# A change to a kernel

A Trainium2 kernel in Tile. Each change is traced through the code before it is run; then its result is given, and at the end why.

## The inputs

From the reference program:

~~~python
D_MODEL = 1024
BATCH = 1
SEQ = 512
DEPTH = 2
MEM_LEN = 256
HEAD_DIM = 64
N_SB_HEADS = 8
N_FOX_HEADS = 8
N_MEM_HEADS = 4
MEM_HEAD_DIM = 128
SB_W = N_SB_HEADS * HEAD_DIM
FOX_W = N_FOX_HEADS * HEAD_DIM
MEM_W = N_MEM_HEADS * MEM_HEAD_DIM
N_BRANCH = 3
IN_W = 3 * SB_W + 3 * FOX_W + N_FOX_HEADS + MEM_W
D_FF = ((8 * D_MODEL // 3 + 127) // 128) * 128
Q_BLOCK = 128
RMS_EPS = 1e-6
kernel_name = 'hybrid_sb_fox_mem_macaron'
_drawn_inputs = setup_inputs
def setup_inputs(seed: int = 0) -> dict:
    key = jax.random.key(seed)
    ks = jax.random.split(key, 32)
    L = DEPTH
    def w(k, shape, fan_in):
        return jax.random.normal(k, shape, jnp.float32) * (fan_in ** -0.5)
    def gain(k, shape):
        return 1.0 + 0.05 * jax.random.normal(k, shape, jnp.float32)
    return {
        'x': jax.random.normal(ks[0], (BATCH, SEQ, D_MODEL), jnp.float32),
        'mem': jax.random.normal(ks[1], (BATCH, MEM_LEN, D_MODEL), jnp.float32),
        'ffn1_pre_g': gain(ks[2], (L, D_MODEL)),
        'ffn1_post_g': gain(ks[3], (L, D_MODEL)),
        'ffn1_w_gate': w(ks[4], (L, D_MODEL, D_FF), D_MODEL),
        'ffn1_w_up': w(ks[5], (L, D_MODEL, D_FF), D_MODEL),
        'ffn1_w_down': w(ks[6], (L, D_FF, D_MODEL), D_FF),
        'mix_pre_g': gain(ks[7], (L, D_MODEL)),
        'mix_post_g': gain(ks[8], (L, D_MODEL)),
        'w_in': w(ks[9], (L, D_MODEL, IN_W), D_MODEL),
        'b_forget': 2.0 + 0.5 * jax.random.normal(ks[10], (L, N_FOX_HEADS), jnp.float32),
        'mem_norm_g': gain(ks[11], (D_MODEL,)),
        'w_mem_kv': w(ks[12], (L, D_MODEL, 2 * MEM_W), D_MODEL),
        'w_gate': w(ks[13], (L, D_MODEL, N_BRANCH * D_MODEL), D_MODEL),
        'b_gate': 0.02 * jax.random.normal(ks[14], (L, N_BRANCH * D_MODEL), jnp.float32),
        'w_br_sb': w(ks[15], (L, SB_W, D_MODEL), SB_W),
        'w_br_fox': w(ks[16], (L, FOX_W, D_MODEL), FOX_W),
        'w_br_mem': w(ks[17], (L, MEM_W, D_MODEL), MEM_W),
        'w_out': w(ks[18], (L, D_MODEL, D_MODEL), D_MODEL),
        'ffn2_pre_g': gain(ks[19], (L, D_MODEL)),
        'ffn2_post_g': gain(ks[20], (L, D_MODEL)),
        'ffn2_w_gate': w(ks[21], (L, D_MODEL, D_FF), D_MODEL),
        'ffn2_w_up': w(ks[22], (L, D_MODEL, D_FF), D_MODEL),
        'ffn2_w_down': w(ks[23], (L, D_FF, D_MODEL), D_FF),
    }
def setup_inputs(seed=0):
    import zlib
    import numpy as np
    out = dict(_drawn_inputs(seed))
    spreads = {}
    factors = {'mem_norm_g': 5.854, 'b_gate': 7.169}
    for name, (base, spread) in spreads.items():
        noise = np.random.default_rng([zlib.crc32(name.encode()), seed]).standard_normal(out[name].shape)
        drawn = base * np.exp(spread * noise) if base else spread * noise
        out[name] = __import__('jax').numpy.asarray(drawn.astype(out[name].dtype))
    for name, factor in factors.items():
        out[name] = (out[name] * factor).astype(out[name].dtype)
    return out
~~~

## The kernel

This version passes the check below. Parts that the changes do not touch are left out, as marked.

~~~python
import itertools
from contextlib import ExitStack, contextmanager
import concourse.bass as bass
import concourse.tile as tile
from concourse import mybir
from concourse.masks import make_identity
from concourse._compat import with_exitstack
F32 = mybir.dt.float32
F32R = mybir.dt.float32r
BF16 = mybir.dt.bfloat16
AF = mybir.ActivationFunctionType
ALU = mybir.AluOpType
AX = mybir.AxisListType
PSUM = bass.MemoryType.PSUM
P = 128
# ... lines 16 to 45 left out
):
    nc = tc.nc
    _, S, D = x.shape
    M = mem.shape[1]
    L = w_in.shape[0]
    NT = S // P
    ND = D // P
    MT = M // P
# ... lines 54 to 58 left out
    NF = 22
    FC = 8
    NC = 2
# ... lines 62 to 65 left out
    sb = ctx.enter_context(tc.tile_pool(name="sb", bufs=1))
# ... lines 67 to 79 left out
        return sb.tile([P, S], F32, tag="f32t", bufs=5, name=name)
    BUFS = {"u": 2, "v": 6, "q": 2, "k": 2, "o": 8, "tri": 2, "raw": 2, "rs": 1, "cs": 1, "wh": 4, "wl": 4, "f": 4}
    def stile(shape, tag, name, dt=F32R):
        return sb.tile(shape, dt, tag=tag, bufs=BUFS[tag], name=name)
    def blk(tag, name):
        return stile([P, 2, S], tag, name)
    def pbank(tag, name):
        return ps.tile([P, S], F32, tag=tag, bufs=4, name=name)
# ... lines 88 to 91 left out
    def vectors():
# ... lines 93 to 127 left out
        at = next(k for k in reversed(range(len(traced))) if traced[k] is mark or traced[k].name == mark.name) + 1
# ... lines 129 to 136 left out
    HALVES = (slice(0, S // 2), slice(S // 2, S))
    FULL = slice(0, S)
    def split(h_ap, l_ap, src, scale=None, later=False):
        if scale is None:
            both = [nc.scalar.copy(h_ap, src)]
            make = lambda: nc.vector.tensor_tensor(l_ap, src, h_ap.bitcast(F32), ALU.subtract)
        else:
            both = [nc.scalar.activation(h_ap, src, AF.Copy, scale=scale)]
            make = lambda: nc.vector.scalar_tensor_tensor(l_ap, src, scale, h_ap.bitcast(F32), ALU.mult, ALU.subtract)
        if later:
            return make
        both.append(make())
        if Q.pinned:
            for ins in both:
                tc.keep_in_program_order(ins)
# ... lines 152 to 155 left out
    def sigmoid_neg(t, z, bias):
        log1p_exp(t, z, bias=bias)
        nc.vector.scalar_tensor_tensor(t, z, bias, t, ALU.add, ALU.max)
        nc.scalar.activation(t, t, AF.Exp, scale=-1.0)
    def mm3(pt, lh, ll, rh, rl, start, stop, free=False):
        nc.tensor.matmul(pt, lh, rh, start=start, stop=False, skip_group_check=free)
        nc.tensor.matmul(pt, lh, rl, start=False, stop=False, skip_group_check=free)
        nc.tensor.matmul(pt, ll, rh, start=False, stop=stop, skip_group_check=free)
    def gemm(pt, units, m, act, ks=None):
        last = sum(un.nk for un in units) - 1
        for un in units:
            for k in range(un.nk):
                kk = un.k0 + k
                if ks is not None and kk not in ks:
                    continue
                c = slice(m * P, (m + 1) * P)
                ah, al = act(kk)
                mm3(pt, un.h[:, k, c], un.l[:, k, c], ah, al, kk == 0, kk == last)
                yield 3 * pt.shape[1] * PE_US
    def quad_act(ts):
        return lambda k, c=FULL: (ts[k // 4][:, k % 4, 0, c], ts[k // 4][:, k % 4, 1, c])
    def list_act(ts):
        return lambda k, c=FULL: (ts[k][:, 0, c], ts[k][:, 1, c])
    PE_US = 1 / 2370.0
    class Unit:
        def __init__(self, src, k0, nk, c0, ncol, name, scale=None):
            self.tags, self.place = ("wh", "wl"), "raw"
            self.src, self.k0, self.nk, self.c0, self.ncol, self.name, self.scale = src, k0, nk, c0, ncol, name, scale
# ... lines 184 to 195 stand in the diff
        def load(self):
            if self.h is not None:
                return
            self.fetch()
            self.split_from(self.raw[:])
# ... lines 201 to 208 stand in the diff
            if isinstance(self.tags, str):
                both = stile([P, 2] + shape[1:], self.tags, "w_" + self.name)
                self.h, self.l = both[:, 0], both[:, 1]
            else:
                self.h = stile(shape, self.tags[0], "wh_" + self.name)[:]
# ... lines 214 to 227 stand in the diff
                                     .rearrange("(k p) c -> p k c", p=P))
        def fetch(self):
            if self.fetched:
# ... lines 231 to 270 stand in the diff
        def get(self, *key):
            if key not in self.got:
                self.got[key] = self.make(*key)
# ... lines 274 to 285 stand in the diff
            self.jobs.append((units, run, ready))
            return len(self.jobs)
        def step(self, limit):
            while True:
                if self.gen is None:
                    if self.at >= limit:
                        return None
                    units, run, ready = self.jobs[self.at]
                    if ready is not None and not ready():
# ... lines 295 to 299 left out
                    self.gen = run()
                for us_ in self.gen:
                    self.since += us_
                    return us_
                self.gen = None
                self.at += 1
                self.since = 0.0
        def load_ahead(self, n=AHEAD):
            ahead, i = 0, self.at + 1
            while i < len(self.jobs) and ahead < n:
                for un in self.jobs[i][0]:
# ... lines 311 to 314 left out
        def load_next(self, n):
            for units, _, _ in self.jobs[self.at + 1:]:
                for un in units:
                    if un.h is None:
                        if n == 0:
                            return
                        un.load()
                        n -= 1
        def fetch_ahead(self):
# ... lines 324 to 332 stand in the diff
        def past(self, n, us_, limit):
            self.until(n)
            while self.at == n and self.since < us_ and self.step(limit) is not None:
                pass
        def spawn(self, chain):
            self.chains.append([self.t, chain])
        def weave(self, chain, limit, must=0):
            self.chains, self.t = [], 0.0
            if chain is not None:
                self.spawn(chain)
            while self.chains or self.at < must:
                c = min(self.chains, key=lambda c: c[0]) if self.chains else None
                if c is not None and c[0] <= self.t:
                    kind, us_ = next(c[1], (None, 0.0))
                    if kind is None:
                        self.chains.remove(c)
                    elif kind == "pe":
                        self.t += us_
                    else:
                        c[0] = self.t + us_
                    continue
                dt = self.step(limit)
                if dt is not None:
                    self.t += dt
                else:
                    assert self.chains or self.at >= must
                    self.t = max([self.t] + [min(c[0] for c in self.chains)] if self.chains else [self.t])
    Q = Queue()
    hT = []
    hsave = nc.dram_tensor("hsave", (NT, P, D), F32, kind="Internal").ap()
    HF = (slice(0, S), slice(S, D))
    FULL_D = slice(0, D)
    def new_h(name):
        hT[:] = [stile([P, D], "o", f"h{name}_{t}", F32) for t in range(NT)]
    assert D == 32 * 32
    RS = -16.0
    def rstd(st, a, b=None):
        s, m, y, w = st[:, a:a + 1], st[:, 3:4], st[:, 4:5], st[:, 5:6]
        if b is None:
            nc.scalar.activation(y, s, AF.Ln, bias=eps_t[:])
            nc.vector.tensor_scalar(m, s, D * EPS, None, ALU.add)
        else:
            nc.vector.tensor_scalar(m, s, st[:, b:b + 1], D * EPS, ALU.add, ALU.add)
            nc.scalar.activation(y, m, AF.Ln)
        nc.scalar.activation(y, y, AF.Exp, scale=-0.5)
# ... lines 378 to 380 left out
    class Sub:
        def __init__(self, name, g_post, g_pre, half, tag, slack=0.0):
            self.slack = slack
            self.name, self.g_post, self.g_pre, self.half, self.tag = name, g_post, g_pre, half, tag
            self.done, self.us = set(), []
        def ready(self, tiles):
            return lambda: self.done.issuperset(tiles)
        def begin(self):
            self.fs = [stile([P, D], "f", f"f{self.name}_{t}", F32) for t in range(NT)]
        def gains(self, quick=False):
            if quick:
                ones, rows = tmp("ones")[0:1, 0:P], [tmp(f"grow{hf}")[0:1] for hf in range(2)]
# ... lines 393 to 404 left out
            self.sf, self.sh = ([sb.tile([P, 6], F32, tag="ns" + x, bufs=NT, name=f"n{x}{self.name}_{t}")
                                 for t in range(NT)] for x in "fh")
        def squared(self, src, st, a, junk):
            nc.scalar.activation(junk, src, AF.Square, accum_out=st[:, a:a + 1])
        def scaled(self, dst, src, hf):
            c = RS * (0.5 if self.half else 1.0)
            nc.vector.scalar_tensor_tensor(dst, src, c, self.gp[:, HF[hf]], ALU.mult, ALU.mult)
        def alloc(self):
            if not self.us:
                self.us = [stile([P, 4, 2, S], "u", f"us_{self.name}_{i}") for i in range(2)]
# ... lines 415 to 418 left out
        def residual(self, t):
            r = rstd(self.sf[t], 0, 1)
            f, h = self.fs[t], hT[t]
            if self.g_pre is None:
                for c in HF:
                    nc.vector.scalar_tensor_tensor(h[:, c], f[:, c], r, h[:, c], ALU.mult, ALU.add)
                    nc.sync.dma_start(out[0, t * P:(t + 1) * P, c], h[:, c])
            else:
                nc.vector.scalar_tensor_tensor(h[:], f[:], r, h[:], ALU.mult, ALU.add)
                self.squared(h[:], self.sh[t], 0, f[:])
        def normed(self, t, parts=(FULL_D,)):
            r = rstd(self.sh[t], 0)
            for c in parts:
                nc.vector.scalar_tensor_tensor(self.fs[t][:, c], hT[t][:, c], r, self.gq[:, c], ALU.mult, ALU.mult)
        def turned(self, t):
            self.alloc()
            ts_ = slice(t * P, (t + 1) * P)
            for hf in range(2):
                pt = pbank("z", f"ut{self.name}_{t}_{hf}")
# ... lines 438 to 440 left out
                split(self.us[hf][:, :, 0, ts_], self.us[hf][:, :, 1, ts_],
                      pt[:].rearrange("p (e q) -> p e q", e=4), scale=RS)
            self.done.add(t)
        def chain(self, t):
            self.residual(t)
            if self.g_pre is not None:
                yield ("wait", W_H)
                self.normed(t)
                yield ("wait", W_U[t] + self.slack)
# ... lines 450 to 471 stand in the diff
        def halved(f, ug, uu, half):
            if half == 0:
                st["p"] = [pbank("mm", f"p{x}{name}_{f + m}") for x in "gu" for m in range(2)]
            else:
                Q.hold, Q.pinned = False, True
                Q.load_ahead()
                Q.pinned = False
            c = HALVES[half]
            for uns, pts in ((ug, st["p"][:2]), (uu, st["p"][2:])):
                for low in (False, True):
                    for un in uns:
                        for k, (m, pt) in itertools.product(range(un.nk), enumerate(pts)):
                            kk, cols = un.k0 + k, slice(m * P, (m + 1) * P)
                            wh, wl = un.h[:, k, cols], un.l[:, k, cols]
                            ah, al = act(kk, c)
                            if low:
                                nc.tensor.matmul(pt[:, c], wh, al, start=False, stop=False, skip_group_check=True)
                                nc.tensor.matmul(pt[:, c], wl, ah, start=False, stop=kk == ND - 1, skip_group_check=True)
                            else:
                                nc.tensor.matmul(pt[:, c], wh, ah, start=kk == 0, stop=False, skip_group_check=True)
                            yield (1 + low) * S // 2 * PE_US
# ... lines 493 to 507 stand in the diff
                nc.vector.tensor_tensor(f, f, pt, ALU.add)
                return f
            s = tmp(f"f{name}_{t}")
            nc.vector.tensor_tensor(s[:], f, pt, ALU.add)
            return s[:]
        def first_factor(ci, n):
            a = lambda i, j: hr[2 * ci + j][:, :, HALVES[i]]
            nm = f"{name}_{ci}_{n}"
            h, l = (stile([P, FC // 2, S // 2], "v", f"a{x}{nm}")[:] for x in "hl")
            if n == 2:
                st["s", ci] = stile([P, FC // 2, S // 2], "v", f"as{nm}", F32)[:]
            s = st.get(("s", ci))
            if n == 2:
                nc.vector.tensor_tensor(s, a(1, 0), a(1, 1), ALU.add)
            elif n == 3:
                nc.vector.tensor_tensor(s, s, a(0, 0), ALU.subtract)
            elif n == 4:
                nc.vector.tensor_tensor(s, a(0, 1), s, ALU.subtract)
# ... lines 526 to 537 stand in the diff
            if n in (0, 1, 2):
                st["b", SUM[n]] = [pbank("z", f"pd{name}_{ci}_{n}_{e}") for e in range(2)]
            pts = st["b", SUM[n]]
            h, l = st["a", ci, n]
            opens, ends = n in (0, 1, 2), n in (1, 4, 6)
            for un in uns:
                for k in range(un.nk):
                    kk = un.k0 + k
                    for e in range(2):
                        c = slice(e * P, (e + 1) * P)
                        mm3(pts[e][:], h[:, kk, c], l[:, kk, c], un.h[:, k], un.l[:, k], opens and kk == 0,
                            ends and kk == FC // 2 - 1, free=True)
                        yield 3 * S * PE_US
            i, hf = TO[n]
            for e in range(2):
                f = dst.fs[2 * i + e][:, HF[hf]]
                if ci == 0 and n in (0, 2, 3, 6):
                    nc.scalar.copy(f, pts[e][:])
# ... lines 556 to 603 stand in the diff
        def tiles(uns, hf, ts, done=None):
            pts = [pbank("mm", f"p{name}_{hf}_{t}") for t in ts]
            for un in uns:
                for k in range(un.nk):
                    kk = un.k0 + k
                    for t, pt in zip(ts, pts):
                        ah, al = act(kk, slice(t * P, (t + 1) * P))
                        mm3(pt[:], ah, al, un.h[:, k], un.l[:, k], kk == 0, kk == ktiles - 1)
                        yield 3 * S * PE_US
                if done is not None:
                    done()
            last = len(ts) == 1
            for t, src in [(t, emit(t, hf, pt[:], last)) for t, pt in zip(ts, pts)]:
                dst.result(t, hf, src)
        def late(uns, hf, t):
            Q.hold = True
            ends = t == NT - 1 and not marks["next"][0]
            yield from tiles(uns, hf, (t,), (lambda: Q.load_next(1)) if ends else None)
            Q.spawn(dst.chain(t))
            if ends:
                Q.hold = False
        uns = [[Unit(w, k, 2, hf * S, S, f"{name}_{i}_{k}") for k in range(0, ktiles, 2)] for i, hf in enumerate((0, 1, 0))]
        def first():
            for un in uns[1] + marks["next"][0]:
                un.load()
            if before is not None:
                before()
            dst.gains()
            yield from tiles(uns[0], 0, PAIRS[0])
        def second():
            again = iter(uns[2])
            yield from tiles(uns[1], 1, PAIRS[1], lambda: next(again).load())
        Q.add(uns[0], first)
        marks["next"] = [], []
        marks["late"] = Q.add([], lambda: iter(()))
        for t in PAIRS[0]:
            Q.add(uns[1] if t == 0 else [], lambda t=t: late(uns[1], 1, t))
        Q.add(marks["next"][0], second)
        for t in PAIRS[1]:
            marks["end"] = Q.add(uns[2] if t == 2 else marks["next"][1], lambda t=t: late(uns[2], 0, t))
    mem_rstd = cst.tile([P, MT, 2], F32, name="mem_rstd")
    def mem_norm(l, mn):
        mn[:] = [stile([P, ND, M], "tri", f"mn{l}_{i}") for i in range(2)]
        raws = []
        for t in range(MT):
            raw = stile([P, D], "v", f"mraw{l}_{t}", F32)
            nc.sync.dma_start(raw[:], mem[0, t * P:(t + 1) * P, :])
            if l == 0:
                ss = mem_rstd[:, t]
                nc.scalar.activation(mn[t][:, 0:D // M], raw[:].rearrange("p (a b) -> p a b", b=M), AF.Square,
                                     accum_out=ss[:, 0:1])
                nc.vector.tensor_scalar(ss[:, 0:1], ss[:, 0:1], 1.0 / D, EPS, ALU.mult, ALU.add)
                nc.scalar.activation(ss[:, 1:2], ss[:, 0:1], AF.Ln)
                nc.scalar.activation(ss[:, 1:2], ss[:, 1:2], AF.Exp, scale=-0.5)
                nc.vector.tensor_scalar(ss[:, 0:1], ss[:, 0:1], ss[:, 1:2], None, ALU.mult)
                nc.vector.tensor_scalar(ss[:, 0:1], ss[:, 0:1], ss[:, 1:2], None, ALU.mult)
                nc.vector.tensor_scalar(ss[:, 0:1], ss[:, 0:1], -0.5, 1.5, ALU.mult, ALU.add)
                nc.vector.tensor_scalar(ss[:, 1:2], ss[:, 1:2], ss[:, 0:1], None, ALU.mult)
            nc.vector.tensor_scalar(raw[:], raw[:], mem_rstd[:, t, 1:2], None, ALU.mult)
            raws.append(raw)
        yield 0.0
        for i in range(ND // 2):
            pt = pbank("z", f"mt{l}_{i}")
            for j in range(2):
                for t in range(MT):
                    nc.tensor.transpose(pt[:, j * M + t * P:j * M + (t + 1) * P],
                                        raws[t][:, (2 * i + j) * P:(2 * i + j + 1) * P], ident[:])
            for j in range(2):
                d = 2 * i + j
                src = pt[:, j * M:(j + 1) * M]
                nc.scalar.activation(mn[0][:, d], src, AF.Copy, scale=memg[:, d:d + 1])
                nc.vector.scalar_tensor_tensor(mn[1][:, d], src, memg[:, d:d + 1],
                                               mn[0][:, d].bitcast(F32), ALU.mult, ALU.subtract)
            yield 0.45
    def mem_kv(l, mn, ks, vs):
# ... lines 679 to 686 left out
        def values(c, un):
            vt = stile([P, 2, MT, 256], "v", f"mv{l}_{c}")
            pt = yield from vproj(un, mact, range(MT), f"pmv{l}_{c}")
            split(vt[:, 0].rearrange("p t c -> p (t c)"), vt[:, 1].rearrange("p t c -> p (t c)"), pt[:])
            vs.append(vt)
# ... lines 692 to 694 left out
        un = [wpair(w_mem_kv[l], ND, 512 + c * 256, f"mv{l}_{c}") for c in range(2)]
        Q.add(un[0], lambda: values(0, un[0]))
        return lambda: Q.add(un[1], lambda: values(1, un[1]))
    def vproj(units, act, tiles, name):
        pt = pbank("mm", name)
        for i, t in enumerate(tiles):
            o = pt[:, i * 256:(i + 1) * 256]
            ts_ = slice(t * P, (t + 1) * P)
            for un in units:
                for k in range(un.nk):
                    ah, al = act(un.k0 + k)
                    first = i == 0 and un.k0 + k == 0
# ... lines 707 to 712 left out
        t = stile([P, 1 + 2 * TRIW // P, P], "tri", name)
        nc.gpsimd.memset(t[:, 0].bitcast(F32), 0.0)
        return t
    def tri_part(t, part, kt, lo=0):
# ... lines 717 to 721 left out
        r, rl, _ = HEAD_ROWS[j]
# ... lines 723 to 732 left out
    def transposed(ptile, name):
        tri = tri_tile("pt" + name)
# ... lines 735 to 740 left out
    def stick_head(q, k, vts, pj, j, ot, name):
# ... lines 742 to 746 left out
        for i in reversed(range(NT)):
# ... lines 748 to 759 left out
            back = t[:, w - 1::-1]
# ... lines 761 to 772 left out
        r, ro, _ = HEAD_ROWS[j]
# ... lines 774 to 780 left out
    def fox_head(q, k, vts, pj, j, qk, ot, name, ahead):
# ... lines 782 to 794 left out
            st = sb.tile([P, 2], F32, tag="st", bufs=8, name=f"st{name}_{i}")
# ... lines 796 to 803 left out
        tri = transposed(ptile, name)
# ... lines 805 to 809 left out
    def mem_head(q, ks, vs, hd, ot, name, begun):
        scale = P ** -0.5
        pts = []
        for i2 in range(NT // 2):
            pz = pbank("z", f"z{name}_{i2}")
            for e in range(2):
                i = 2 * i2 + e
                qs = slice(i * P, (i + 1) * P)
                kk = ks[hd // 2]
# ... lines 819 to 836 left out
        tri = stile([P, 2, MT * S], "tri", "pt" + name)
# ... lines 838 to 869 left out
        cs = stile([P, S], "cs", f"cs{l}")
# ... lines 871 to 875 left out
    def mixing(l, src, ks, vs, rest, dst):
        act = lambda k, c=FULL: quad_act(src.us)(k, c)
        st, marks = {}, {}
# ... lines 879 to 886 left out
        def v_gates(br, c, un):
            st["fl"] = sb.tile([P, NT, NH], F32, tag="fl", bufs=1, name=f"fl{l}")
            for t in range(NT):
# ... lines 890 to 893 left out
                for un1 in un:
                    for k in range(un1.nk):
                        kk = un1.k0 + k
# ... lines 897 to 909 left out
        def proj(key, un, scale):
            nm = f"{key[0]}{l}_{key[1]}_{key[2]}"
# ... lines 912 to 943 left out
        def merge(br, w_br, dp, apart=False):
            ug = wpair(w_gate[l], ND, br * D + dp * 256, f"wg{l}_{br}_{dp}", scale=-1.0)
            ub = wpair(w_br[l], NP, dp * 256, f"wb{l}_{br}_{dp}")
            gate = {}
            def sigmoid(m):
                d = 2 * dp + m
                nm = f"{l}_{br}_{d}"
                pg = pbank("mm", "pg" + nm)
# ... lines 952 to 954 left out
            def run():
# ... lines 956 to 958 left out
                for m in range(2):
                    d = 2 * dp + m
                    nm = f"{l}_{br}_{d}"
# ... lines 962 to 989 left out
        marks[heads[0]] = len(Q.jobs)
        for i, (br, _) in enumerate(heads):
# ... lines 992 to 1008 left out
        down(w_out[l], ND, lambda k, c=FULL: list_act(st["ms"])(k, c), lambda t, hf, pt, last: pt, f"wo{l}", dst, marks, reload)
        def run():
# ... lines 1011 to 1014 left out
            def mems():
# ... lines 1016 to 1019 left out
                def part(g):
                    for kind, us_ in g:
                        yield (kind, us_)
                        if kind == "wait":
                            return
                gen = head(0)
                yield from part(gen)
                for i in range(NMH):
# ... lines 1028 to 1030 left out
                    for kind, us_ in gen:
                        if kind == "wait" and i + 1 == NMH:
# ... lines 1033 to 1036 left out
                    gen = following
# ... lines 1038 to 1067 left out
    subs = [Sub("x", None, (0, 0), False, "k")]
# ... lines 1069 to 1073 left out
        for _ in range(n):
            tc.keep_in_program_order(nc.tensor.matmul(wps[:], wsb[:, 0:P], wsb[:, 0:S], start=True, stop=True))
    def begin():
        sub = subs[0]
        new_h("x")
        Q.hold = True
# ... lines 1080 to 1083 left out
        ug = Q.jobs[0][0]
        for un in ug[2:]:
            un.place = "v"
        for un in ug[:2]:
            un.fetch()
        nc.sync.dma_start(hT[2][:], x[0, 2 * P:3 * P, :])
        for un in ug[2:]:
# ... lines 1091 to 1095 left out
        def turn(t, hf):
# ... lines 1097 to 1101 left out
            lows[t, hf] = split(sub.us[hf][:, :, 0, ts_], sub.us[hf][:, :, 1, ts_],
                                pt[:].rearrange("p (e q) -> p e q", e=4), scale=RS, later=True)
        def stats(t):
            sub.squared(hT[t][:], sub.sh[t], 0, sub.fs[t][:])
            return rstd(sub.sh[t], 0)
        def scaled(t, hf, r):
            nc.vector.scalar_tensor_tensor(sub.fs[t][:, HF[hf]], hT[t][:, HF[hf]], r, sub.spread[hf][:], ALU.mult, ALU.mult)
        with in_order(nc.scalar, nc.vector):
# ... lines 1110 to 1116 left out
            low0 = ug[0].split_from(ug[0].raw[:], later=True)
# ... lines 1118 to 1121 left out
            low1 = ug[1].split_from(ug[1].raw[:], later=True)
# ... lines 1123 to 1125 left out
            ug[0].loaded()
# ... lines 1127 to 1129 left out
            ug[1].loaded()
# ... lines 1131 to 1133 left out
            for un in ug[2:]:
                un.load()
            for pt, c in zip(sub.spread, HF):
                nc.scalar.copy(sub.gq[:, c], pt[:])
            sub.squared(hT[3][:], sub.sh[3], 0, sub.fs[3][:])
            sub.normed(3)
        sub.done.update((0, 1))
        for t, us_ in ((2, 6.5), (3, 3.2)):
# ... lines 1142 to 1147 stand in the diff
    wps, wsb = pbank("z", "warm"), tmp("warm").bitcast(BF16)
    nc.vector.memset(wsb[:, 0:S], 0.0)
    mc = None
# ... lines 1151 to 1157 stand in the diff
            Q.weave(begin(), ma["first"])
            more_constants()
        else:
            for part, units in zip(mc["next"], (ma["early"][:2], ma["early"][2:])):
                part.extend(units)
# ... lines 1163 to 1169 stand in the diff
    boundary(mc, mc["end"], mc["end"])
_INS = ['x', 'mem', 'ffn1_pre_g', 'ffn1_post_g', 'ffn1_w_gate', 'ffn1_w_up', 'ffn1_w_down',
        'mix_pre_g', 'mix_post_g', 'w_in', 'b_forget', 'mem_norm_g', 'w_mem_kv', 'w_gate', 'b_gate',
        'w_br_sb', 'w_br_fox', 'w_br_mem', 'w_out',
        'ffn2_pre_g', 'ffn2_post_g', 'ffn2_w_gate', 'ffn2_w_up', 'ffn2_w_down']
def kernel(**inputs):
    import numpy as _np
    import concourse.bacc as _bacc
# ... lines 1178 to 1180 left out
    for name in _INS:
        a = _np.ascontiguousarray(inputs[name])
        arrays[f"in_{name}_dram"] = a
        args.append(nc.dram_tensor(f"in_{name}_dram", a.shape, mybir.dt.from_np(a.dtype), kind="ExternalInput").ap())
    args.append(nc.dram_tensor("out_0_dram", (1, 512, 1024), F32, kind="ExternalOutput").ap())
# ... lines 1186 to 1189 left out
~~~

## The check

Each version is built for the chip and then run in the instruction-level simulator with its race detector on. The run must end, and the outputs must be finite and agree with the reference within bounds. A version can fail by a data race, a semaphore race, a deadlock, NaN or inf, wrong values, a read of memory that it has not written, or a refusal by the build. The simulator fills memory that was never written with NaN and refuses most reads of bytes that still belong to an earlier tile. Tile gives a tile its slot at its first write; tiles of one tag take their slots in the order in which the code first writes them, while other ready work may be reordered; a deadlock over slots is found when the kernel is built.

## Change 1, to the kernel above

~~~diff
--- before.py
+++ after.py
@@ -184,12 +184,10 @@
             self.h = self.raw = None
         def waits(self):
             return self.raw is None and self.h is None
-        def ring(self):
-            return self.place == "raw"
         def fetch(self):
             if not self.waits():
                 return
-            Q.fetched += self.ring()
+            Q.took(self.place, 1)
             self.raw = stile([P, self.nk, self.ncol], self.place, "raw_" + self.name, F32)
             nc.sync.dma_start(self.raw[:], self.src[self.k0 * P:(self.k0 + self.nk) * P, self.c0:self.c0 + self.ncol]
                               .rearrange("(k p) c -> p k c", p=P))
@@ -201,8 +199,7 @@
             self.loaded()
         def loaded(self):
             self.raw = None
-            if self.ring():
-                Q.fetched -= 1
+            Q.took(self.place, -1)
             Q.fetch_ahead()
         def split_from(self, raw, **how):
             shape = [P, self.nk, self.ncol]
@@ -214,14 +211,12 @@
                 self.l = stile(shape, self.tags[1], "wl_" + self.name)[:]
             return split(self.h, self.l, raw, scale=self.scale, **how)
     class BlockUnit(Unit):
-        BLOCKS = ((0, 0), (1, 0), (0, 0), None, None, (0, 1), (1, 0))
-        def __init__(self, n, src, rows, k0, nk, ncol, keep, name):
+        BLOCKS = ((0, 0), (1, 0), (0, 0), (1, 1), (1, 1), (0, 0), (1, 0))
+        def __init__(self, n, src, rows, k0, nk, ncol, keep, name, place="raw"):
             super().__init__(src, k0, nk, 0, ncol, name)
-            self.n, self.rows, self.keep, self.fetched = n, rows, keep, False
+            self.n, self.rows, self.keep, self.fetched, self.place = n, rows, keep, False, place
         def waits(self):
             return not self.fetched
-        def ring(self):
-            return self.BLOCKS[self.n] is not None
         def block(self, dst, b):
             r = (b[0] * self.rows + self.k0) * P
             return nc.sync.dma_start(dst, self.src[r:r + self.nk * P, b[1] * self.ncol:(b[1] + 1) * self.ncol]
@@ -231,40 +226,22 @@
                 return
             self.fetched = True
             if self.n == 2:
-                tc.keep_in_program_order(self.block(self.keep.get(0, self.k0), (0, 1)))
-            if self.n == 3:
-                tc.keep_in_program_order(self.block(self.keep.get(1, self.k0), (1, 1)))
-            if self.ring():
-                Q.fetched += 1
-                self.raw = stile([P, self.nk, self.ncol], "raw", "raw_" + self.name, F32)
-                self.block(self.raw[:], self.BLOCKS[self.n])
+                tc.keep_in_program_order(self.block(self.keep.get(self.k0), (0, 1)))
+            Q.took(self.place, 1)
+            self.raw = stile([P, self.nk, self.ncol], self.place, "raw_" + self.name, F32)
+            self.block(self.raw[:], self.BLOCKS[self.n])
         def load(self):
             if self.h is not None:
                 return
             self.fetch()
-            t = self.keep.get(0, self.k0) if self.n >= 2 else None
-            b = self.keep.get(1, self.k0) if self.n >= 3 else None
-            if self.n < 2:
-                src = self.raw[:]
-            elif self.n == 2:
-                nc.vector.tensor_tensor(t, t, self.raw[:], ALU.subtract)
-                src = t
-            elif self.n == 3:
-                nc.vector.tensor_tensor(t, b, t, ALU.subtract)
-                src = t
-            elif self.n == 4:
-                src = b
-            elif self.n == 5:
-                nc.vector.tensor_tensor(b, b, self.raw[:], ALU.subtract)
-                src = b
-            else:
-                nc.vector.tensor_tensor(t, t, self.raw[:], ALU.subtract)
-                src = t
+            src = raw = self.raw[:]
+            if self.n in (2, 3, 5, 6):
+                t = self.keep.get(self.k0)
+                src = raw if self.n == 5 else t
+                a, b = (t, raw) if self.n in (2, 5) else (raw, t)
+                nc.vector.tensor_tensor(src, a, b, ALU.subtract)
             self.split_from(src)
-            if self.ring():
-                self.raw = None
-                Q.fetched -= 1
-            Q.fetch_ahead()
+            self.loaded()
     class Keep:
         def __init__(self, make):
             self.make, self.got = make, {}
@@ -274,12 +251,13 @@
             return self.got[key]
     def wpair(src, ktiles, c0, name, scale=None):
         return [Unit(src, k, min(4, ktiles - k), c0, 256, f"{name}_{k}", scale) for k in range(0, ktiles, 4)]
+    RINGS = {"raw": BUFS["raw"], "o": 0}
     class Queue:
         AHEAD = 4
         def __init__(self):
             self.jobs, self.at, self.gen, self.hold = [], 0, None, False
             self.chains, self.t = [], 0.0
-            self.fetched = 0
+            self.fetched = {place: 0 for place in RINGS}
             self.pinned = False
             self.since = 0.0
         def add(self, units, run, ready=None):
@@ -324,9 +302,12 @@
             for units, _, _ in self.jobs[self.at:]:
                 for un in units:
                     if un.waits():
-                        if un.ring() and self.fetched == BUFS["raw"]:
+                        if un.place in RINGS and self.fetched[un.place] == RINGS[un.place]:
                             return
                         un.fetch()
+        def took(self, place, n):
+            if place in RINGS:
+                self.fetched[place] += n
         def until(self, n):
             while self.at < n and self.step(n) is not None:
                 pass
@@ -450,22 +431,29 @@
                 self.turned(t)
                 yield ("pe", 0.9)
     W_H, W_U = 4.8, (8.0, 7.0, 6.5, 6.5)
-    def ffn(l, src, wg, wu, wd, dst, name, spare, aside=None):
+    NG = 2
+    ORDER = (0, 2, 1, 3, 4, 5, 6)
+    SUM = (0, 1, 2, 0, 2, 0, 0)
+    TO = ((0, 0), (0, 0), (1, 1), (0, 1), (0, 1), (1, 1), (1, 0))
+    park = [nc.dram_tensor(f"park{i}", (NT, P, D), F32, kind="Internal").ap() for i in range(2 * L)]
+    def ffn(l, src, wg, wu, wd, dst, name, spare, parked, plan, aside=None):
         hid, st = {}, {}
         hr = {}
+        f0 = NC * FC
         tags = ["q"] * 2 + ["o"] * 4
         act = lambda k, c=FULL: quad_act(src.us)(k, c)
+        def hidden_rows(i):
+            if i not in hr:
+                hr[i] = stile([P, FC // 2, S], ("k", "tri")[i // 2], f"hr{name}_{i}", F32)
+            return hr[i]
         def hidden(f, pg, pu):
             s = tmp(f"s{name}_{f}")
             nc.scalar.activation(s[:], pg[:], AF.Silu)
-            if f < NC * FC:
-                i = 2 * f // FC
-                if f % (FC // 2) == 0:
-                    hr[i] = stile([P, FC // 2, S], ("k", "tri")[f // FC], f"hr{name}_{i}", F32)
-                nc.vector.tensor_tensor(hr[i][:, f % (FC // 2)], pu[:], s[:], ALU.mult)
+            if f < f0:
+                nc.vector.tensor_tensor(hidden_rows(2 * f // FC)[:, f % (FC // 2)], pu[:], s[:], ALU.mult)
                 return
             nc.vector.tensor_tensor(s[:], pu[:], s[:], ALU.mult)
-            hid[f] = blk(tags[f - NC * FC], f"hid{name}_{f}")
+            hid[f] = blk(tags[f - f0], f"hid{name}_{f}")
             split(hid[f][:, 0], hid[f][:, 1], s[:])
             if f == NF - 1:
                 tc.keep_in_program_order(nc.scalar.preload_act_table_set("natural_log_exp_and_others"))
@@ -493,15 +481,125 @@
             if half == 1:
                 for m in range(2):
                     hidden(f + m, st["p"][m], st["p"][2 + m])
-        def gates(f, ug):
-            st[f] = [pbank("mm", f"pg{name}_{f + m}") for m in range(2)]
-            for m in range(2):
+                leave()
+        def leave():
+            if parked is not None:
+                for t in range(NT):
+                    nc.sync.dma_start(parked[t], hT[t][:])
+            RINGS["o"] = 2
+            Q.fetch_ahead()
+        def back():
+            new_h(f"f{name}")
+            for t in range(NT):
+                if parked is not None:
+                    nc.sync.dma_start(hT[t][:], parked[t])
+                else:
+                    nc.sync.dma_start(hT[t][:], x[0, t * P:(t + 1) * P, :])
+        def gates(f, ug, ms=range(2)):
+            if ms[0] == 0:
+                st[f] = [pbank("mm", f"pg{name}_{f + m}") for m in range(2)]
+            for m in ms:
                 yield from gemm(st[f][m][:], ug, m, act)
-        def ups(f, uu):
-            for m in range(2):
+        def ups(f, uu, ms=range(2)):
+            for m in ms:
                 pu = pbank("mm", f"pu{name}_{f + m}")
                 yield from gemm(pu[:], uu, m, act)
                 hidden(f + m, st[f][m], pu)
+        def block(i, j, part):
+            return src.us[j][:, :, part, HALVES[i]]
+        def sums():
+            whole = lambda nm: stile([P, 4, S // 2], "f", nm + name, F32)[:]
+            tt = nc.vector.tensor_tensor
+            def fp32(i, j):
+                t = whole(f"x{i}{j}")
+                tt(t, block(i, j, 0).bitcast(F32), block(i, j, 1).bitcast(F32), ALU.add)
+                return t
+            def pair(n, t):
+                h, l = (stile([P, 4, S // 2], "o" if n == 4 else "v", f"u{x}{name}_{n}")[:] for x in "hl")
+                split(h, l, t)
+                st["u", n] = h, l
+            x21 = fp32(1, 0)
+            s = fp32(1, 1)
+            yield
+            tt(s, x21, s, ALU.add)
+            pair(2, s)
+            yield
+            x11 = fp32(0, 0)
+            tt(s, s, x11, ALU.subtract)
+            pair(3, s)
+            yield
+            tt(x11, x11, x21, ALU.subtract)
+            tt(s, block(0, 1, 0).bitcast(F32), s, ALU.subtract)
+            tt(s, s, block(0, 1, 1).bitcast(F32), ALU.add)
+            yield
+            pair(4, s)
+            yield
+            pair(5, x11)
+        def beside(gen, steps, every):
+            for i, us_ in enumerate(gen):
+                if i % every == 0:
+                    next(steps, None)
+                yield us_
+            for _ in steps:
+                pass
+        def in_product(n):
+            if n in (0, 1, 6):
+                i, j = ((0, 0), (0, 1), None, None, None, None, (1, 1))[n]
+                return [block(i, j, part) for part in range(2)]
+            return st["u", n]
+        def feature_product(ci, up, n, uns):
+            nm = f"{name}{'gu'[up]}_{ci}_{n}"
+            if n in (0, 1, 2):
+                st["c", n] = [pbank("z" if n == 0 else "mm", f"pw{nm}_{e}") for e in range(2)]
+            if n == 1:
+                for e in range(2):
+                    nc.scalar.copy(st["c", 1][e][:], st["c", 0][e][:])
+            if n == 0:
+                if not up:
+                    st["s", ci] = {}
+            pts = st["c", SUM[n]]
+            h, l = in_product(n)
+            opens, ends = n in (0, 2), n in (1, 4, 6)
+            for un in uns:
+                for k in range(un.nk):
+                    kk = un.k0 + k
+                    for f in range(FC // 2):
+                        c = slice(f * P, (f + 1) * P)
+                        o = pts[f // 2][:, (f % 2) * S // 2:(f % 2 + 1) * S // 2]
+                        mm3(o, un.h[:, k, c], un.l[:, k, c], h[:, kk], l[:, kk], opens and kk == 0 and f % 2 == 0,
+                            ends and kk == FC // 2 - 1, free=True)
+                        yield 3 * (S // 2) * PE_US
+            if n == 0:
+                return
+            q = TO[n]
+            g = st["s", ci]
+            if not up and q not in g:
+                g[q] = stile([P, FC // 2, S // 2], "f", f"s{name}_{ci}_{q[0]}{q[1]}", F32)[:]
+            g = g[q]
+            r = hidden_rows(2 * ci + q[1])[:, :, HALVES[q[0]]] if up else g
+            for e in range(2):
+                p = pts[e][:].rearrange("p (f q) -> p f q", f=2)
+                re, ge = r[:, 2 * e:2 * e + 2], g[:, 2 * e:2 * e + 2]
+                if n in (2, 3):
+                    nc.scalar.copy(re, p)
+                elif n in (4, 5):
+                    nc.vector.tensor_tensor(re, re, p, ALU.add)
+                elif up:
+                    nc.vector.tensor_tensor(re, p, ge, ALU.mult)
+                else:
+                    nc.scalar.activation(re, p, AF.Silu)
+            if n in (4, 5):
+                if up:
+                    nc.vector.tensor_tensor(r, r, g, ALU.mult)
+                else:
+                    nc.scalar.activation(r, r, AF.Silu)
+        def feature_products(ci, up):
+            w, nm = (wu if up else wg)[l, :, ci * FC * P:(ci + 1) * FC * P], f"{'gu'[up]}{name}_{ci}"
+            keep = Keep(lambda k0: stile([P, 2, S], "o", f"t{nm}_{k0}", F32)[:])
+            for n in ORDER:
+                uns = [BlockUnit(n, w, ND // 2, k, 2, S, keep, f"{nm}_{n}_{k}", ("raw", "o")[k // 2])
+                       for k in range(0, ND // 2, 2)]
+                yield uns, (lambda n=n, uns=uns: feature_product(ci, up, n, uns))
         def down_out(t, hf, pt, last):
             f = dst.fs[t][:, HF[hf]]
             if not last:
@@ -526,12 +624,11 @@
             elif n == 5:
                 nc.vector.tensor_tensor(s, a(0, 0), a(1, 0), ALU.subtract)
             src = (a(0, 0), a(0, 1), s, s, s, s, a(1, 1))[n]
-            split(h, l, src, scale=-1.0 if n == 6 else None)
+            split(h, l, src)
             st["a", ci, n] = h, l
-        SUM = (0, 1, 2, 0, 2, 0, 0)
-        TO = ((0, 0), (0, 0), (1, 1), (0, 1), (0, 1), (1, 1), (1, 0))
         def product(ci, n, uns):
             if n == 0 and ci == 0:
+                RINGS["o"] = 0
                 dst.begin()
             if n < 6:
                 first_factor(ci, n + 1)
@@ -556,48 +653,54 @@
                 else:
                     nc.vector.tensor_tensor(f, f, pts[e][:], ALU.add)
         def products(ci):
-            def make(i, k0):
-                if ci == 0:
-                    return stile([P, 2, S], "qo"[i], f"bt{name}_{i}_{k0}", F32)[:]
-                if k0 == 0:
-                    st["bt", i] = stile([P, 2, 2, S], "k", f"bt{name}_{i}", F32)
-                return st["bt", i][:, k0 // 2]
-            keep, w = Keep(make), wd[l, ci * FC * P:(ci + 1) * FC * P]
+            keep = Keep(lambda k0: stile([P, 2, S], "o", f"bt{name}_{ci}_{k0}", F32)[:])
+            w = wd[l, ci * FC * P:(ci + 1) * FC * P]
             for n in range(7):
                 uns = [BlockUnit(n, w, FC // 2, k, 2, S, keep, f"d{name}_{ci}_{n}_{k}") for k in range(0, FC // 2, 2)]
                 yield uns, (lambda n=n, uns=uns: product(ci, n, uns))
-        marks, todo = {}, iter(())
-        for f in range(0, NF, 2):
+        marks, made = {}, {}
+        def plain(f):
             ug = wpair(wg[l], ND, f * P, f"g{name}_{f}")
             uu = wpair(wu[l], ND, f * P, f"u{name}_{f}")
-            if f == 0:
-                marks["early"] = ug + uu
-                for un, place in zip(ug + uu, ("tri", "tri", (spare, spare), (spare, spare))):
-                    un.tags = place
-                Q.add(ug + uu, lambda ug=ug, uu=uu: halved(0, ug, uu, 0), src.ready((0, 1)))
-                Q.add([], lambda ug=ug, uu=uu: halved(0, ug, uu, 1), src.ready(range(NT)))
-                marks["first"] = len(Q.jobs)
-                continue
-            ci = f // FC if f % FC == FC - 2 and f < NC * FC else None
-            Q.add(ug, lambda f=f, ug=ug: gates(f, ug))
-            for one in todo:
-                Q.add(*one)
-                break
-            if ci is not None:
-                Q.add([], lambda ci=ci: iter(first_factor(ci, 0) or ()))
-            Q.add(uu, lambda f=f, uu=uu: ups(f, uu))
-            if ci is not None:
-                todo = products(ci)
-            for one in todo:
-                Q.add(*one)
-                break
-            if f == FC - 2 and name == "a0":
-                Q.add([], vectors)
+            return ug, uu
+        def first_pair():
+            ug, uu = plain(f0)
+            marks["early"] = ug + uu
+            for un, place in zip(ug + uu, ("tri", "tri", (spare, spare), (spare, spare))):
+                un.tags = place
+            Q.add(ug + uu, lambda: halved(f0, ug, uu, 0), src.ready((0, 1)))
+            Q.add([], lambda: halved(f0, ug, uu, 1), src.ready(range(NT)))
+            marks["first"] = len(Q.jobs)
+        def queue(what):
+            kind, n = what[0], what[1]
+            if kind in "gu":
+                if n not in made:
+                    made[n] = plain(n)
+                ms = (what[2],) if what[-1] in (0, 1) and len(what) == 3 else range(2)
+                uns = made[n][kind == "u"]
+                run = (lambda: gates(n, uns, ms)) if kind == "g" else (lambda: ups(n, uns, ms))
+                if what[-1] == "sums":
+                    run = (lambda: beside((gates if kind == "g" else ups)(n, uns), sums(), 3))
+                Q.add(uns if ms[0] == 0 else [], run)
+            elif kind == "a":
+                Q.add([], lambda: iter(first_factor(n, 0) or ()))
+            else:
+                if what not in made:
+                    made[what] = products(n) if kind == "d" else feature_products(n, kind == "U")
+                for one in made[what]:
+                    Q.add(*one)
+                    break
+        first_pair()
+        for what in plan:
+            queue(what)
+        for what in made.values():
+            assert isinstance(what, tuple) or not list(what)
+        if name == "a0":
+            Q.add([], vectors)
         if aside is not None:
             Q.add([], aside)
-        f0 = NC * FC
         hact = lambda k, c=FULL: (hid[f0 + k][:, 0, c], hid[f0 + k][:, 1, c])
-        down(wd[l, f0 * P:], NF - f0, hact, down_out, f"d{name}", dst, marks)
+        down(wd[l, f0 * P:], NF - f0, hact, down_out, f"d{name}", dst, marks, back)
         return marks
     def down(w, ktiles, act, emit, name, dst, marks, before=None):
         PAIRS = ((0, 1), (2, 3))
@@ -1142,6 +1245,9 @@
             yield ("wait", us_)
             sub.turned(t)
             yield ("pe", 0.9)
+    PLAN = [("g", 18), ("u", 18, "sums")] + 7 * [("G", 0)] + 7 * [("U", 0)] + 7 * [("G", 1)] + 6 * [("U", 1)] \
+        + [("a", 0), ("U", 1), ("d", 0), ("d", 0), ("g", 20, 0), ("d", 0), ("d", 0), ("g", 20, 1), ("d", 0), ("d", 0),
+           ("u", 20, 0), ("a", 1), ("d", 0), ("d", 1), ("d", 1), ("u", 20, 1)] + 6 * [("d", 1)]
     def boundary(before, must, limit):
         Q.until(before["late"])
         Q.weave(None, limit, must)
@@ -1151,7 +1257,7 @@
     for l in LAYERS:
         i, mn = 3 * l, []
         ma = ffn(l, subs[i], ffn1_w_gate, ffn1_w_up, ffn1_w_down, subs[i + 1], f"a{l}", "v",
-                 lambda l=l, mn=mn: mem_norm(l, mn))
+                 park[2 * l] if l else None, PLAN, lambda l=l, mn=mn: mem_norm(l, mn))
         rest = mem_kv(l, mn, *kvs[l])
         mb = mixing(l, subs[i + 1], *kvs[l], rest, subs[i + 2])
         if l == 0:
@@ -1163,7 +1269,7 @@
             boundary(mc, mc["end"], ma["first"])
         boundary(ma, ma["end"], mb["first"])
         mb["run"]()
-        mc = ffn(l, subs[i + 2], ffn2_w_gate, ffn2_w_up, ffn2_w_down, subs[i + 3], f"c{l}", "o")
+        mc = ffn(l, subs[i + 2], ffn2_w_gate, ffn2_w_up, ffn2_w_down, subs[i + 3], f"c{l}", "o", park[2 * l + 1], PLAN)
         for part, units in zip(mb["next"], (mc["early"][:2], mc["early"][2:])):
                 part.extend(units)
         boundary(mb, mb["end"], mc["first"])
~~~

### Trace

1. Hunks in order.
- `Unit`: `ring()` removed; `fetch` and `loaded` count per place through `Q.took`.
- `BlockUnit`: new `BLOCKS`; every n fetches a `raw` tile under tag `place`; one kept tile per k0.
- `RINGS`, `Queue.fetched`, `fetch_ahead`, `took`: limits for "raw" (2) and "o" (0 or 2).
- `ffn` head: DRAM `park`, lazy `hidden_rows` (tags k, tri), `f0 = 16`.
- `leave`/`back`: hT to DRAM and back; `gates`/`ups` take `ms`; `sums` (tags f, v, o); `feature_product` (PSUM z, mm); `feature_products` (tag o).
- `first_factor`: sign of n=6 dropped; `product` sets `RINGS["o"] = 0`; keep on tag o.
- Queueing by `PLAN`; `down` gets `back`; callers pass `park`.

2. Weight algebra in `load`. With B blocks, t starts as B12. n=2: t = B12−B11. n=3: (a,b) = (raw,t), t = B22−B12+B11. n=4: raw B22. n=5: `src = raw`, raw = t−B11 = B22−B12, t kept. n=6: t = B21−t, the negative of the earlier t−B21, which matches dropping `scale=-1.0`. The down products keep their values.

3. Activation factors in `sums`. s = A21+A22 (n=2), s−A11 (n=3), A12−s (n=4), A11−A21 (n=5); `in_product` gives A11, A12, A22 for n = 0, 1, 6. These are the same seven factors as `first_factor`. Operands are SBUF float32 views on VectorE. `beside` finishes the generator with `for _ in steps`, so `st["u", 2..5]` exist before ("G",0). `PLAN` holds 7 U1, 7 d0 and 8 d1 entries; the eighth loops over an exhausted generator and adds nothing.

4. Sums in `feature_product`, ORDER 0,2,1,3,4,5,6, P_n the product. Banks: c0 (z) takes n = 0,3,5,6; c2 (mm) takes 2,4; c1 (mm) takes 1.
- n=0: c0 = P0, return.
- n=2: P2 copied to quarter (1,1).
- n=1: c1 must equal P0+P1 for quarter (0,0).
- n=3: c0 = P0+P3, copied to (0,1); n=4: (0,1) += P2+P4, then Silu or multiply.
- n=5: (1,1) += P0+P3+P5; n=6: c0 complete gives (1,0).
Checking (1,1): A11 coefficient B11−(B22−B12+B11)+(B22−B12) = 0, so the scheme is consistent. Every quarter of `g` is written by the gate pass before the up pass reads it.

5. Flags within c0 and c2. `o` is columns 0:256 for even f and 256:512 for odd f. `opens and kk == 0 and f % 2 == 0` starts once per bank: f=0 on bank 0, f=2 on bank 1. The Trainium skill, "PSUM — Partial Sum Buffer", states that the start flag clears the written-bits over the whole bank and a later matmul without it overwrites where the bit is clear. So f=1 and f=3 overwrite at kk=0 and add for kk=1..3. Correct.

6. The n=1 group. `opens = n in (0, 2)`, so no matmul into c1 carries start; the seed is `nc.scalar.copy(st["c", 1][e][:], st["c", 0][e][:])`, PSUM to PSUM in fp32 on ScalarE, a legal operand pair. The same page warns that ScalarE writes neither set nor clear the bits: a matmul without start adds onto engine-written data only where the bit is set, and only a zero seed is safe either way. Question: are the bits of the two "mm" banks all set at that point? Earlier users of tag mm:
- `halved`: half 0 starts and writes 0:256; half 1 has `start=kk == 0` again, which clears the bank and sets only 256:512. All four mm banks end with columns 0:256 clear.
- `gates(18)` takes two mm tiles and `ups(18)` two more, each through `gemm` over the full [128, 512] with start at kk=0: all bits set afterwards.
Do those four tiles cover all four slots? `hidden(f+m, p[m], p[2+m])` frees p0,p2 then p1,p3. pg18 and pg19 live until `hidden` in `ups`; pu18 takes a third slot. pu19 follows pu18 directly on TensorE, while pg18 and pu18 are held until Silu and the multiply finish, so the first free slot is the fourth. Even if one slot were skipped, c2 (allocated first, n=2) writes both halves of its banks after one start and leaves all bits set; only c1 landing on a skipped slot would fail.
Middle trips (U0, G1, U1): mm banks were used only by c2 and c1, whose matmuls set bits and, for c1, clear none. `gates(20)` comes after U1. Each later `ffn` repeats halved, g18, u18 before G0. The seed is therefore added to, provided the fourth slot goes to pu19.

7. PSUM slots. z has 4: c0 holds 2 until n=6's evacuation; the next round's c0 takes the other 2. mm has 4: c2 holds 2 until n=4, c1 holds 2 only through n=1. In the d phase `product` uses z, with at most two groups live, and pg20/pg21/pu use mm. Reading c0 between n=0 and n=3 is a tracked tile dependency; both copies run on ScalarE.

8. Tag "o", 8 slots, G phase. After `leave` stores hT, its four slots are released. Live: u4 h,l (2), keep for k0 = 0, 2 (2), raw ring (2), hid18 and hid19 (tags[2], tags[3] = "o", 2). Total 8. The next round's keep is fetched at n=2, second in ORDER; `fetch_ahead` stops at its n=0, k=2 unit when 2 are pending. Its n=2 units can be fetched once loading has passed n=6 of the present round, whose split is the last reader of the old keep; those loads are written earlier and wait on nothing later. In ffn "c", `uu` of the first pair also sits on "o" (4 tiles) beside 4 hT; with `RINGS["o"]` at 0 the test `0 == 0` returns before any o fetch until `leave`.
At `RINGS["o"] = 0` in `product`, all U1 units are loaded, so the count is 0. d phase: hid18..21 (4), keep (2), plus the next keep (2) = 8; u4 is dead after U1 n=4. `back` needs 4 once the keeps are dead: `first` loads after d1 n=6's split, 4+4 = 8. Tight, without a cycle.

9. Tags f, v, tri. f (4): `sums` uses 3, dead after `pair(5)`; each gate round holds 4 quarters until U n=6, and `dst.begin()` follows U1. v (6): u2, u3, u5 take 6; in "a", spare v tiles die with `halved`. `first_factor(0,0)` comes before U1 n=6, when u5 is already dead, and hr0, hr1 are complete from U0. hr2, hr3 on tri follow `ug` of the first pair. Largest tile per tag is unchanged: [P,2,S] fp32 is 4096 bytes, equal to hT.

10. Park. `parked[t]` is written in `leave` and read in `back`, one tensor per call, tracked by Tile. `src.ready(range(NT))` places `leave` after all `turned`, so hT is final. For a0, hT holds x, reloaded from `x`; the writes for tiles other than 2 are left out.

11. Weighing. Algebra, flags and slot counts close. The riskiest access is the unstarted accumulation onto the copied seed in c1, closed by the full-bank `gemm` writes of `("g", 18), ("u", 18, "sums")` placed before G0. If that slot assumption fails, wrong values follow; a slot deadlock on "o" ranks next. The forecast is a pass.

Verdict before the run: it passes the check (chance of passing: 66 in 100).

### Result

The version passed the check. It also gave the right result on a Trainium2 chip.

## Why change 1 passed

A near version deadlocked:

~~~text
DeadlockException: Deadlock detected!
Tile cs1_17508 (needed by I-17509, InstMemset from kernel.py::974) is waiting for a slot of tag 'cs' of pool 'sb' (bufs=1); all of that tag's slots are held by cs0_5868.
Tile hra0_3_2159 (needed by I-2160, InstTensorCopy from kernel.py::584) is waiting for a slot of tag 'k' of pool 'sb' (bufs=2); all of that tag's slots are held by hra0_0_1312, hra0_1_1245.
Tile wh_ua0_1_6_0_2292 (needed by I-2294, InstTensorCopy from kernel.py::141) is waiting for a slot of tag 'wh' of pool 'sb' (bufs=4); all of that tag's slots are held by wh_ua0_1_4_0_2162, wh_ua0_1_4_2_2168, wh_ua0_1_5_0_2230, wh_ua0_1_5_2_2237.
[cut]
~~~

From that version to this one:

~~~diff
--- before.py
+++ after.py
@@ -445,5 +445,5 @@
         def hidden_rows(i):
             if i not in hr:
-                hr[i] = stile([P, FC // 2, S], ("k", "tri")[2 * i // FC], f"hr{name}_{i}", F32)
+                hr[i] = stile([P, FC // 2, S], ("k", "tri")[i // 2], f"hr{name}_{i}", F32)
             return hr[i]
         def hidden(f, pg, pu):
~~~

The place that the near version broke is the tag of the hidden rows. `hidden_rows(2 * ci + q[1])` makes four tiles, i = 0..3, and `BUFS` gives "k" and "tri" two slots each. hr0 and hr1 are written in U0 and last read by `first_factor(0, ·)` in the d0 products, which `PLAN` puts after all of U1, where hr2 and hr3 are written. All four are live together. `("k", "tri")[i // 2]` gives 0, 0, 1, 1: two tiles per tag.

The near version's `2 * i // FC` gives 0, 2//8, 4//8, 6//8, all 0, so four tiles ask for two "k" slots. The message shows this: `hra0_3` waits for 'k', held by `hra0_0` and `hra0_1`. hr3 comes first because n=2, with `TO` (1, 1), is the first product that evacuates.

The message is cut, so the rest of the cycle is likely this: n=4 and n=5 add into banks whose copies to hr3 are stuck, so their weights keep all four 'wh' slots. The d0 weights queue behind `wh_ua0_1_6_0`, so hr0 and hr1 are never freed.

The rule comes from the code and the message: tiles of a tag that are live together must fit `bufs`. That deadlock is found at build and gives no program.

The trace in hindsight. Steps 6, 8 and 9 decided the forecast; the counts hold (7 U1, 7 d0, 8 d1, 8 on "o").

Step 9 gave the deciding line one clause, "hr2, hr3 on tri", and never counted tag "k" or worked out `i // 2`.

Step 6 rested on a guess about the builder, "the first free slot is the fourth". The pass shows that the copied seed in `st["c", 1]` was added to in the simulator, which follows the written-bits; the separate chip run also gave the right result. Which slot pu19 took is not shown.

Step 10 rested on left-out writes of hT. The result settles the doubt of a deadlock on "o".

To carry over. When a change reorders producers and consumers or rewrites the expression that picks a tile's tag, evaluate the expression for every index. Then count the tiles live together under each tag against its `bufs`.
